# A change to a kernel

A Trainium2 kernel in Tile. Each change is traced through the code before it is run; then its result is given, and at the end why.

## The inputs

From the reference program:

~~~python
D_MODEL = 1024
BATCH = 1
SEQ = 1024
DEPTH = 1
CHUNK = 64
PLE_DIM = 256
ROPE_THETA = 10000.0
NORM_EPS = 1e-6
GLA_HEADS = 4
GLA_WIDTH = D_MODEL // 2
GLA_DK = GLA_WIDTH // 2 // GLA_HEADS
GLA_DV = GLA_WIDTH // GLA_HEADS
GLA_GATE_RANK = 16
GLA_GATE_NORM = 16.0
DIFF_HEADS = 4
DIFF_WIDTH = D_MODEL - GLA_WIDTH
DIFF_DV = DIFF_WIDTH // DIFF_HEADS
DIFF_DQK = DIFF_DV // 2
Q_BLOCK = 128
D_FF = 256 * ((8 * D_MODEL // 3 + 255) // 256)
CONV_W = 3
IN_SIZES = (GLA_HEADS * GLA_DK, GLA_HEADS * GLA_DK, GLA_WIDTH, GLA_WIDTH, GLA_GATE_RANK,
            DIFF_WIDTH, DIFF_WIDTH, DIFF_WIDTH)
IN_COLS = sum(IN_SIZES)
kernel_name = "hymba_gla_diffattn_convffn_ple"
_first_inputs = setup_inputs
_narrow_inputs = setup_inputs
~~~

The reference program's inputs, by name, type and shape:

~~~text
x: float32 [1, 1024, 1024]
p: float32 [1, 1, 1024, 256]
positions: int32 [1, 1024]
norm_mix: float32 [1, 1024]
w_in: float32 [1, 1024, 3088]
w_a_up: float32 [1, 16, 256]
b_a: float32 [1, 256]
gla_norm: float32 [1, 512]
lam_q1: float32 [1, 64]
lam_k1: float32 [1, 64]
lam_q2: float32 [1, 64]
lam_k2: float32 [1, 64]
diff_norm: float32 [1, 512]
w_out: float32 [1, 1024, 1024]
norm_ffn: float32 [1, 1024]
w_up: float32 [1, 1024, 5632]
conv_w: float32 [1, 3, 5632]
conv_b: float32 [1, 5632]
w_down: float32 [1, 2816, 1024]
norm_ple: float32 [1, 1024]
w_ple_gate: float32 [1, 1024, 1024]
w_ple_proj: float32 [1, 256, 1024]
norm_final: float32 [1024]
~~~

## The kernel

This version passes the check below. Parts that the changes do not touch are left out, as marked.

~~~python
import heapq
from contextlib import ExitStack
import concourse.bass as bass
import concourse.tile as tile
from concourse import mybir
from concourse.masks import make_identity
from concourse._compat import with_exitstack
F32 = mybir.dt.float32
F32R = mybir.dt.float32r
I32 = mybir.dt.int32
BF16 = mybir.dt.bfloat16
AF = mybir.ActivationFunctionType
ALU = mybir.AluOpType
AX = mybir.AxisListType
PSUM = bass.MemoryType.PSUM
P = 128
# ... lines 17 to 37 left out
T = 1024
D = 1024
KB = D // P
HALF = 512
# ... lines 42 to 60 left out
class Line:
# ... lines 62 to 65 left out
        self.done, self.held, self.alias = {}, {}, {}
    def op(self, eng, cols, fn, prio=2, after=(), delay=0.0, key=None):
        self.n += 1
        key = key or self.n
        o = [eng, 0.07 + cols * {"A": 0.00087, "V": 0.00104, "G": 0.0023}[eng], fn, prio, list(after), self.now + delay, key]
        self.place(o)
        return key
# ... lines 73 to 104 left out
    def need(self, *keys):
        for key in keys:
            while key not in self.done:
                if not self.next(1e9):
                    raise ValueError(key)
            self.now = max(self.now, self.done[key] + 0.1)
@with_exitstack
def kernel_body(ctx: ExitStack, tc: tile.TileContext, a, out, dbg=None):
# ... lines 113 to 120 left out
    def split(raw, hi, lo, lo_eng=None):
        act.copy(hi, raw)
# ... lines 123 to 125 left out
    wp = ctx.enter_context(tc.tile_pool(name="wp", bufs=2))
    xu = ctx.enter_context(tc.tile_pool(name="xu", bufs=16))
# ... lines 128 to 151 left out
    def after(ins):
# ... lines 153 to 158 left out
    def xt(shape, dt=F32R):
        wcnt[0] += 1
        return xu.tile(shape, dt, name=f"xt{wcnt[0]}", tag="xu")
    def raw_tile(src, shape):
        t = wp.tile(shape, F32, name=f"raw{wcnt[0]}", tag="raw")
        wcnt[0] += 1
        sp.dma_start(t, src)
        return t
    def load_w(src, shape, lo_eng=None, new=None):
        raw = raw_tile(src, shape)
        n = wcnt[0]
        if new is None:
            hi = wp.tile(shape, F32R, name=f"wh{n}", tag="w", bufs=8)
            lo = wp.tile(shape, F32R, name=f"wl{n}", tag="w", bufs=8)
        else:
            hi, lo = new(0), new(1)
# ... lines 175 to 185 left out
        while not all(k in line.done and line.done[k] + 0.2 <= line.now for k in keys):
            if next(fill, 1):
                line.need(*keys)
    with ExitStack() as ph:
        ph.enter_context(tc.manual_schedule(engines={pe.engine, act.engine, dve.engine, pool.engine}))
        r1 = ph.enter_context(tc.tile_pool(name="r1", bufs=1, side="right"))
        pd = ph.enter_context(tc.tile_pool(name="pd", bufs=2, space=PSUM))
        pm = ph.enter_context(tc.tile_pool(name="pm", bufs=1, space=PSUM))
        pn = ph.enter_context(tc.tile_pool(name="pn", bufs=1, space=PSUM))
        line = Line()
# ... lines 196 to 200 left out
        for h in range(2):
            for x in (xh, xl):
                x.append([xt([P, 2, HALF]) for _ in range(4)])
# ... lines 204 to 213 left out
        def prepare(k, delay=3.0, after=()):
# ... lines 215 to 219 left out
            hl = []
            wts.append(hl)
            def hi():
                for nm in ("wh", "wl"):
                    wcnt[0] += 1
                    hl.append(wp.tile(shape, F32R, name=f"{nm}{wcnt[0]}", tag="w", bufs=8))
                act.copy(hl[0], raw)
            k_ = line.op("A", T, hi, 2, after, delay)
            line.op("V", T, lambda: dve.tensor_sub(hl[1], raw, hl[0].bitcast(F32)), 2, (k_,), key=("wf", k))
        nf = [0]
        def fm(k, h, evict):
# ... lines 231 to 236 left out
            ps = pd.tile([P, HALF], F32, name="psd", tag="d")
# ... lines 238 to 245 left out
        with tc.tile_pool(name="st", bufs=1, side="right") as st:
# ... lines 247 to 261 left out
            def chunk(h, kp, ax, aw):
# ... lines 263 to 277 left out
                def weights(f, n, t, key):
                    k_ = line.op("A", n, lambda: act.copy(f(wh_), f(wraw)), 1, delay=t)
                    line.op("V", n, lambda: dve.tensor_sub(f(wl_), f(wraw), f(wh_).bitcast(F32)), 1, (k_,), key=key)
# ... lines 281 to 285 left out
                    line.op("V", HALF, lambda kb=kb, k2=k2: dve.scalar_tensor_tensor(
                        out=xs(xl[h], kb), in0=raw[:, k2], scalar=gmix[:, kb:kb + 1], in1=xs(xh[h], kb).bitcast(F32),
                        op0=ALU.mult, op1=ALU.subtract), 1, (k_,), key=("xl", h, kb))
# ... lines 289 to 299 left out
                    line.op("V", HALF, lambda: dve.tensor_add(acc[h], sq[0][:, 0], sq[0][:, 1]), 3, (k_,), key=("acc", h, 0))
                else:
                    k_ = line.op("V", HALF, lambda: dve.tensor_add(sq[0][:, 0], sq[0][:, 0], sq[0][:, 1]), 3, (k_,))
                    line.op("V", HALF, lambda: dve.tensor_add(acc[h], acc[h], sq[0][:, 0]), 3, (k_, ("acc", h, kp - 1)),
                            key=("acc", h, kp))
# ... lines 305 to 313 left out
            k_ = line.op("A", 200, lambda: act.copy(gaw[:, :, 0:16], gar), 3, delay=18.0)
            line.op("V", 200, lambda: dve.tensor_sub(gaw[:, :, 16:32], gar, gaw[:, :, 0:16].bitcast(F32)), 3, (k_,), key=("gaw",))
# ... lines 316 to 323 left out
            k_ = line.op("V", T, lambda: dve.tensor_copy(ang, angi), 5, delay=29.0)
# ... lines 325 to 337 left out
            k_ = line.op("V", T, lambda: dve.tensor_mul(sinr, sinr, rstd), 4, (k_,))
            line.op("V", T, lambda: dve.tensor_mul(cosr, cosr, rstd), 4, (k_,), key=("cos",))
# ... lines 340 to 373 left out
                        ("V", lambda: dve.scalar_tensor_tensor(out=tmp, in0=ms, scalar=EPS, in1=tmp, op0=ALU.add, op1=ALU.mult)),
                        ("V", lambda: dve.scalar_tensor_tensor(out=rs, in0=tmp, scalar=3.0, in1=rs, op0=ALU.subtract,
                                                               op1=ALU.mult)),
                        ("V", lambda: dve.tensor_scalar(out=rs, in0=rs, scalar1=-0.5, scalar2=None, op0=ALU.mult))):
# ... lines 378 to 385 left out
                k_ = line.op("V", 100, lambda: dve.tensor_copy(rtm[:, 4 * h:4 * h + 4], rtm_ps), 1)
# ... lines 387 to 390 left out
            def low_rank(h):
                line.need(("gaw",))
                ps = pd.tile([P, HALF], F32, name="psga", tag="d")
# ... lines 394 to 403 left out
                line.op("A", HALF, lambda: act.copy(alh[64:96], alr[0]), 3, (k_,), key=("al2", h))
                k_ = line.op("G", HALF, lambda: pool.tensor_copy(alh[0:32], alr[0]), 3, (k_,))
                line.op("V", HALF, lambda: dve.tensor_sub(alh[32:64], alr[0], alh[0:32].bitcast(F32)), 3, (k_, ("al2", h)),
                        key=("al", h))
            line.step(4.0)
            for h in range(2):
# ... lines 410 to 421 left out
                for i in range(4):
                    line.op("A", HALF, lambda tb=4 * h + i, i=i, g_ps=g_ps: act.copy(gv[:, tb], g_ps[i]), 1, key=("gv", 4 * h + i))
# ... lines 424 to 434 left out
                    line.op("V", HALF, lambda: dve.tensor_mul(z[:, cs], ps, rstd[:, cs]), 1, (("rs", h),), key=key)
# ... lines 436 to 442 left out
        with ExitStack() as gs:
            g = gs.enter_context(tc.tile_pool(name="g", bufs=1, side="right", reuse_waits="tile"))
            pa = gs.enter_context(tc.tile_pool(name="pa", bufs=1, space=PSUM))
            po = gs.enter_context(tc.tile_pool(name="po", bufs=2, space=PSUM))
# ... lines 447 to 455 left out
            def rotary(pr, qk, k):
                dst = (qs_d, ks_d)[qk]
                for h in range(2):
                    cs = slice(h * HALF, (h + 1) * HALF)
                    t = {}
                    def new(i, t=t):
                        t[i] = r1.tile([P, HALF], F32, name=f"rt{i}", bufs=(2, 1, 1, 2)[i])
                        return t[i]
                    def ev_a(ps, key, t=t, cs=cs, new=new):
                        k_ = line.op("V", HALF, lambda: dve.tensor_mul(new(0), ps, cosr[:, cs]), 1, (("cos",),))
                        line.op("V", HALF, lambda: dve.tensor_mul(new(1), ps, sinr[:, cs]), 1, (k_,), key=key)
                    def ev_b(ps, key, t=t, cs=cs, new=new):
                        k1 = line.op("V", HALF, lambda: dve.tensor_mul(new(2), ps, sinr[:, cs]), 1)
                        line.op("V", HALF, lambda: dve.tensor_mul(new(3), ps, cosr[:, cs]), 1, (k1,), key=key)
                        ka = line.op("G", HALF, lambda: pool.tensor_sub(t[0], t[0], t[2]), 1, (k1,))
                        kb_ = line.op("G", HALF, lambda: pool.tensor_add(t[3], t[3], t[1]), 1, (key,))
                        for x, i, k_ in ((0, 0, ka), (1, 3, kb_)):
                            r_ = {}
                            def hi(x=x, i=i, r_=r_):
# ... lines 475 to 480 left out
                                else:
                                    act.copy(r_["h"], t[i])
# ... lines 483 to 511 left out
            def decays(u):
# ... lines 513 to 528 left out
                    ka = line.op("A", HALF, lambda: act.activation(tile_("sa"), ps, AF.Abs, bias=ba[:, hp:hp + 1]), 1)
                    kb_ = line.op("V", HALF, lambda: dve.tensor_scalar(
                        out=tile_("sb"), in0=ps, scalar1=ba[:, hp:hp + 1], scalar2=0.0, op0=ALU.add, op1=ALU.min), 1)
# ... lines 532 to 534 left out
                    kb_ = line.op("V", HALF, lambda: dve.tensor_sub(t["sb"], t["sb"], t["sa"]), 1, (ka, kb_))
                    kb_ = line.op("V", T, lambda: dve.tensor_tensor_scan(tile_("bb", "sa"), rmask, t["sb"], 0.0,
                                                                         ALU.mult, ALU.add), 1, (kb_,))
                    k_eb = line.op("A", HALF, lambda: act.activation(tile_("eb", bufs=2), t["bb"], AF.Exp, scale=1.0 / 16), 1, (kb_,))
                    k_enb = line.op("A", HALF, lambda: act.activation(tile_("enb", bufs=2), t["bb"], AF.Exp, scale=-1.0 / 16), 1,
                                    (kb_,))
                    k_ed = line.op("V", HALF, lambda: dve.tensor_sub(
                        r3(tile_("ed", bufs=2)), r3(t["bb"])[:, :, CHUNK - 1:CHUNK].to_broadcast([P, 8, CHUNK]), r3(t["bb"])),
                        1, (kb_,))
# ... lines 544 to 547 left out
                    line.op("V", HALF, lambda: dve.tensor_mul(t["ed"], zk, t["ed"]), 1, (k_ed, ("zk", hp, h)), key=("kd", u))
                    line.op("V", HALF, lambda: dve.tensor_mul(tile_("kf", bufs=2), zk, t["enb"]), 1, (k_enb, ("zk", hp, h)),
                            key=("kf", u))
                    line.op("V", HALF, lambda: dve.tensor_mul(tile_("kbt", bufs=2), zk, t["eb"]), 1, (k_eb, ("zk", hp, h)),
                            key=("kbt", u))
                    line.op("V", HALF, lambda: dve.scalar_tensor_tensor(
                        out=t["eb"], in0=zq, scalar=0.125, in1=t["eb"], op0=ALU.mult, op1=ALU.mult), 1,
                        (("kbt", u), ("zq", hp, h)), key=("qf", u))
                    line.op("V", HALF, lambda: dve.scalar_tensor_tensor(
                        out=t["enb"], in0=zq, scalar=0.125, in1=t["enb"], op0=ALU.mult, op1=ALU.mult), 1,
                        (("kf", u), ("zq", hp, h)), key=("qb", u))
                def turned():
# ... lines 560 to 563 left out
                    def copy():
                        d["kdT"] = g.tile([P, 4, P], F32, name="kdT", bufs=2)
                        act.copy(d["kdT"], tp)
                    pm_last[:] = [line.op("A", HALF, copy, 1, key=("kdT", u))]
                return [(lambda: [("al", h), ("z", 0), *pm_last], psx), (lambda: [("kd", u), *pm_last], turned)]
            S = {0: None, 1: None}
            def mix(u, prev):
# ... lines 571 to 573 left out
                def scores(i):
# ... lines 575 to 584 left out
                    def fwd():
                        at[i] = g.tile([P, 2, P], F32, name="at", bufs=2)
                        act.copy(at[i], ap[:, :, 0])
# ... lines 588 to 593 left out
                def inner(i):
                    if i == 0:
                        o_ps.extend(po.tile([P, HALF], F32, name=f"o{e}", tag="o") for e in range(2))
# ... lines 597 to 600 left out
                def outer(c):
                    i, ci = divmod(c % 8, 2)
                    lc = slice(i * P + 64 * ci, i * P + 64 * ci + 64)
                    for e in range(2):
                        rr = slice(64 * e, 64 * e + 64)
                        mm(o_ps[e][:, lc], S[hp, c][rr], d["t"]["eb"][rr, lc], False, ci == 1)
                    line.step(0.2)
                def state(c):
# ... lines 609 to 615 left out
                    def upd():
                        Sn = g.tile([P, P], F32, name="S", bufs=4)
                        if c == 0:
                            dve.tensor_copy(Sn, ds)
                        else:
                            dve.scalar_tensor_tensor(out=Sn, in0=S[hp, c], scalar=d["dec"][:, c % 8:c % 8 + 1],
                                                     in1=ds, op0=ALU.mult, op1=ALU.add)
                        S[hp, c + 1] = Sn
                    line.op("V", 270, upd, 0, (("dec", u),) + ((("S", hp, c),) if c else ()), key=("S", hp, c + 1))
# ... lines 625 to 647 left out
                    k_ = line.op("V", HALF, lambda: dve.scalar_tensor_tensor(
                        out=on[0], in0=ms, scalar=EPS / 8, in1=on[0], op0=ALU.add, op1=ALU.mult), 1, (k_,))
                    pm_last[:] = [k_]
                    k_ = line.op("V", HALF, lambda: dve.scalar_tensor_tensor(
                        out=sq, in0=on[0], scalar=3.0, in1=sq, op0=ALU.subtract, op1=ALU.mult), 1, (k_,))
# ... lines 653 to 657 left out
                def add_state(c):
                    if c < c0 + 8 and c < NCH - 1:
                        add([("kdT", u), ("gvs", 4 * h + (c - c0) // 2)] + ([("S", hp, c)] if c else []), lambda: state(c))
                add([(x, u) for x in ("kf", "kbt", "qf", "qb")], lambda: scores(0))
                add_state(c0)
                for i in range(4):
# ... lines 664 to 667 left out
                    for ci in range(2):
                        c = c0 + 2 * i + ci
                        add_state(c + 1)
                        if c:
                            add([("S", hp, c)], lambda c=c: outer(c))
# ... lines 673 to 694 left out
        def yt(shape, dt=F32R):
            wcnt[0] += 1
            return yu.tile(shape, dt, name=f"yt{wcnt[0]}", tag="yu")
        def head_tile(hd, shape):
            return xt(shape) if hd % 2 else yt(shape)
        def stack(hd, src, parts, m):
            t = head_tile(hd, [P, T])
            if parts == (0, 1):
                pool.dma_start(t.bitcast(F32), src[m].rearrange("d x f t -> (d x f) t"))
            else:
                for d, part in enumerate(parts):
                    pool.dma_start(t.bitcast(F32)[64 * d:64 * d + 64],
                                   src[m, part].rearrange("x f t -> (x f) t"))
# ... lines 708 to 722 left out
        for hd in range(4):
            k = 12 + hd
            z, on = yt([P, T], F32), ctile([P, T], name="on")
            sp.dma_start(on, on_d[hd])
            if hd % 2 == 0:
                ogp = [[yt([P, 2, HALF]) for i in range(2)] for h in range(2)]
# ... lines 729 to 733 left out
                    line.op("V", HALF, lambda: dve.tensor_mul(z[:, cs], ps, rstd[:, cs]), 0, key=key)
# ... lines 735 to 741 left out
            k_ = line.op("V", T, lambda on=on, z=z: dve.tensor_mul(on, on, z), 3, (k_,))
            for h in range(2):
                hi_, lo_ = (ogp[h][i][:, hd % 2] for i in range(2))
                o_ = on[:, h * HALF:(h + 1) * HALF]
                k1 = line.op("A", HALF, lambda hi_=hi_, o_=o_: act.copy(hi_, o_), 3, (k_,))
                line.op("V", HALF, lambda hi_=hi_, lo_=lo_, o_=o_: dve.tensor_sub(lo_, o_, hi_.bitcast(F32)), 3, (k1,))
# ... lines 748 to 755 left out
    pd = ctx.enter_context(tc.tile_pool(name="pd2", bufs=2, space=PSUM, reuse_waits="tile"))
# ... lines 757 to 761 left out
    def proj2(h, sq_tile):
        hs_ = slice(h * HALF, (h + 1) * HALF)
        for q in range(4):
            hs[h].append((xt if h else yt)([P, 2, HALF], F32))
            sp.dma_start(hs[h][q], h1_d[h, q])
        for fb in range(KB):
# ... lines 768 to 771 left out
            ps = pd.tile([P, HALF], F32, name="psw2", tag="d")
# ... lines 773 to 795 left out
    def rooted(key, ms, rs, new):
        tmp = []
        def sqr():
            tmp.append(new())
# ... lines 800 to 818 left out
    def raws_up(n, new=None):
        for i in range(2):
            t = (new or dtile)((P, KB, P))
            sp.dma_start(t, a["w_up"][n + i * NJ])
            W.setdefault(n, {})["raw", i] = t
    def parted(n, name, src, shape, new, prio, after, delay):
        cols = shape[1] * shape[2]
        hl = []
        W[n][name] = hl
        def hi():
            hl.extend(new())
            act.copy(hl[0], src())
        k_ = line.op("A", cols, hi, prio, after, delay)
        line.op("V", cols, lambda: dve.tensor_sub(hl[1], src(), hl[0].bitcast(F32)), prio, (k_,), key=("w", name, n))
    def two(new):
        return lambda: (new([P, KB, P]), new([P, KB, P]))
    def prep_a(n, prio=3, delay=0.0, new=None, after=()):
        parted(n, "a", lambda: W[n]["raw", 0], (P, KB, P), two(new or yt), prio, after, delay)
    def prep_b(n, prio=3, after=(), delay=0.0):
        def new():
            t = dtile((P, 2, 4, P), F32R)
            return t[:, 0], t[:, 1]
        parted(n, "b", lambda: W[n]["raw", 1][:, 4:8], (P, 4, P), new, prio, after, delay)
    def prep_cd(n, prio=3, after=(), delay=0.0, tmp=None, new=None, late=()):
# ... lines 843 to 845 left out
        def s1():
            s_["c"] = tmp((P, KB, P))
            dve.tensor_add(s_["c"][:, 0:4], rv[:, 0:4], rv[:, 4:8])
        k_ = line.op("V", HALF, s1, prio, after, delay)
        k_ = k2 = line.op("V", HALF, lambda: dve.tensor_sub(s_["c"][:, 4:8], s_["c"][:, 0:4], rg[:, 0:4]), prio, (k_,), delay)
        parted(n, "c", lambda: s_["c"], (P, KB, P), two(new or wt), prio, (k_, *late), delay)
# ... lines 852 to 854 left out
        k_ = line.op("V", HALF, s3, prio, (k2,), delay)
        k_ = line.op("V", HALF, lambda: dve.tensor_sub(s_["d"][:, 4:8], rg[:, 4:8], s_["c"][:, 4:8]), prio, (k_,), delay)
        parted(n, "d", lambda: s_["d"], (P, KB, P), two(new or wt), prio, (k_, *late), delay)
# ... lines 858 to 860 left out
    with ExitStack() as ph:
# ... lines 862 to 864 left out
        po = ph.enter_context(tc.tile_pool(name="po2", bufs=1, space=PSUM, reuse_waits="tile"))
# ... lines 866 to 870 left out
        def load_split(src, shape, new, delay, store, key, prio=4, via=None, wait=None):
            if via:
                raw = via(shape, F32)
                sp.dma_start(raw, src)
            else:
                raw = raw_tile(src, shape)
            two = [lambda t: t[:, 0:HALF], lambda t: t[:, HALF:T]] if len(shape) == 2 else [lambda t: t[:, 0], lambda t: t[:, 1]]
            hl = []
            def do(f):
                if not hl:
                    hl.extend((new(shape), new(shape)))
                    store(*hl)
                act.copy(f(hl[0]), f(raw))
            for i, f in enumerate(two):
                mid = line.op("A", HALF, lambda f=f: do(f), prio, (wait,) if wait else (), delay + 0.5 * i)
                le, lo_ = ("G", pool) if key[0] in LOW else ("V", dve)
                line.op(le, HALF, lambda f=f: lo_.tensor_sub(f(hl[1]), f(raw), f(hl[0]).bitcast(F32)), prio, (mid,),
# ... lines 888 to 910 left out
        def score(w, hd, j, i, mp):
# ... lines 912 to 929 left out
            p = aq.tile([P, T if mp else W], F32, name=f"p{mp}", tag="p1" if mp else f"p{W}", bufs=1)
            tw = W * 0.001
            rs = sm.tile([P, 2], F32, name="rsum") if mp else None
            def exp():
                with after(tab2):
# ... lines 935 to 952 left out
        def turn(w, hd, j, kp):
# ... lines 954 to 965 left out
            k_ = line.op("A", wid, lambda: act.copy(th[:, 0:wid], tp[:, 0:wid]), 0)
# ... lines 967 to 992 left out
        def normed(hd, j, ms, osb, sq):
# ... lines 994 to 1017 left out
            k_ = line.op("A", 256, lambda: act.copy(oh[:, oc], osb), PRI[4], (k_,))
            line.op("V", 256, lambda: dve.tensor_sub(ol[:, oc], osb, oh[:, oc].bitcast(F32)), 3, (k_,), key=("n", hd, j))
            issued.add((hd, j))
        def load_part(h):
            load_split(a["w_ple_proj"][h], [P, 2, HALF], yt, DEL[0], lambda hi, lo: wpp.update({h: (hi, lo)}),
                       ("wpp", h), PRI[2], yt)
            load_split(a["pT"][h], [P, 2, HALF], yt, DEL[1], lambda hi, lo: pp.update({h: (hi, lo)}), ("pp", h), PRI[2],
# ... lines 1025 to 1029 left out
        def beside():
            wo = {}
            for tbs in ((0,), (1,), (2,), (3,), (4,), (5,), (6, 7)):
                line.need(*[("e", tb - 2) for tb in tbs if tb > 1])
                ps = [pd.tile([P, HALF], F32, name="pst", tag="d") for tb in tbs]
# ... lines 1035 to 1053 left out
            for h in range(2):
                r = residual(h, 0)
                for q in range(4):
                    for b in range(2):
                        fs = slice((2 * q + b) * P, (2 * q + b + 1) * P)
                        ps = pd.tile([P, HALF], F32, name="psw", tag="d")
# ... lines 1060 to 1077 left out
            for h, c in ((0, 0), (1, 0), (0, 1), (1, 1)):
                line.need(("pp", h), ("wpp", c))
                for q in (2 * c, 2 * c + 1):
                    r = wp.tile([P, 2, HALF], F32, name="ppo", tag="raw")
                    for b in range(2):
                        fs = slice((2 * (q % 2) + b) * P, (2 * (q % 2) + b + 1) * P)
                        ps = pd.tile([P, HALF], F32, name="psp", tag="d")
# ... lines 1085 to 1090 left out
                        def copy(h=h, q=q, b=b, ps=ps, r=r):
                            act.copy(r[:, b], ps)
                            if b:
                                sp.dma_start(pp_d[h, q], r)
                        line.op("A", 512, copy, PRI[6], key=("y", h, q, b))
# ... lines 1096 to 1100 left out
            for _ in proj2(0, lambda q: aq.tile([P, 2, HALF], F32, name="sq3", tag=("p1024", "p1")[q % 2])):
# ... lines 1102 to 1108 left out
            if ahead < len(steps):
                hd, j = steps[ahead]
                for i in range(2):
                    for mp in range(2):
                        items.append(((2 * j + i + 1) * 0.107, lambda i=i, mp=mp: score(ws[ahead], hd, j, i, mp)))
            fills = [(0.64, lambda: next(more, None))] * n
            m = max(len(items), 1)
            res = []
            for x in range(m):
                res += items[x:x + 1]
                res += fills[n * x // m:n * (x + 1) // m]
            return res
        def run(items):
            for _, f in items:
                f()
        def shares(items, weights):
            tot, acc, c, k = sum(x[0] for x in items), 0.0, 0.0, 0
            for wt in weights:
                acc += wt
                out_ = []
                while k < len(items) and (c + 0.5 * items[k][0] <= tot * acc / sum(weights) or acc >= sum(weights) - 1e-6):
                    c += items[k][0]
                    out_.append(items[k])
                    k += 1
                yield out_
            assert k == len(items)
        nsc = [0]
        om = po.tile([P, 2, 256], F32, name="oat")
        od = [[xt([P, T]) for i in range(2)]]
        load_head(1)
        run(work(FILL[0], 0))
        run(work(FILL[1], 1))
        last = None
        for n, (hd, j) in enumerate(steps):
            if n == 4:
                line.need(("e", 7))
                load_v(1, ROWS, NTB)
                od += [[xt([P, T]) for i in range(2)] for _ in range(3)]
                load_head(2)
                load_v(2)
            if n == 8:
                load_head(3)
                load_v(3)
            if n == 12:
                for k in range(4):
                    load_split(a["w_out"][(4 + k) * P:(5 + k) * P, :], [P, D], wt, WOD + WOS * k,
                               lambda hi, lo, k=k: wo2.update({k: (hi, lo)}), ("wo2", k), 5, yt)
            parts = shares(work(FILL[n + 2], n + 2), SHARE + [1.5] * j)
            line.need(line.alias[hd, j, 0], line.alias[hd, j, 1])
            nxt = turn(ws[n], hd, j, 0)
            run(next(parts))
            if last is not None:
                normed(*last)
            run(next(parts))
            if last is not None:
                line.need(("o", last[0], last[1]))
            for kp in range(j + 1):
                cur = nxt
                if kp < j:
                    line.need(("t", hd, j, kp))
                    nxt = turn(ws[n], hd, j, kp + 1)
                value(om[:, 0], hd, j, kp, *cur)
                if kp < j:
                    run(next(parts))
            last = (hd, j, om[:, 1], *squares(hd, j, om[:, 0]))
        run(work(FILL_END, len(steps)))
        normed(*last)
        for _ in more:
            pass
        line.need(("sq", 0, 3))
    ph = ctx.enter_context(ExitStack())
    fp = ph.enter_context(tc.tile_pool(name="fp", bufs=1, side="right", reuse_waits="tile"))
    cwt = fp.tile([P, 2 * NJ, 4], F32, name="cwt")
    sp.dma_start(cwt, a["conv"])
    dve.tensor_scalar(out=gfin, in0=gfin, scalar1=-0.5, scalar2=None, op0=ALU.mult)
    pu = tc.alloc_tile_pool(name="pu", bufs=5, space=PSUM, reuse_waits="tile")
    NP = 2
    def stile(shape=(P, T), dt=F32):
        wcnt[0] += 1
        return fp.tile(list(shape), dt, name=f"s{wcnt[0]}", tag="s", bufs=4)
    def dtile(shape=(P, T), dt=F32):
        wcnt[0] += 1
        return fp.tile(list(shape), dt, name=f"d{wcnt[0]}", tag="d", bufs=4)
    def operand(name, q, src, new, after, prio=1):
        hl = []
        U.setdefault(name, {})[q] = hl
        def hi():
            hl.extend((new([P, 2, HALF]), new([P, 2, HALF])))
            act.copy(hl[0], src())
        k_ = line.op("A", T, hi, prio, after)
        line.op("V", T, lambda: dve.tensor_sub(hl[1], src(), hl[0].bitcast(F32)), prio, (k_,), key=(name, q))
    def scaled(h, q, prio=1):
        k_ = None
        for b in range(2):
            fb = 2 * q + b
            k_ = line.op("V", HALF, lambda fb=fb: dve.scalar_tensor_tensor(
                out=hblk(h, fb), in0=hblk(h, fb), scalar=gffn[:, fb:fb + 1], in1=rstd[:, h * HALF:(h + 1) * HALF],
                op0=ALU.mult, op1=ALU.mult), prio, (("r", h),) + ((k_,) if k_ else ()), key=("x", h, q) if b else None)
    def sums():
        b11, b21, b12, b22 = hs[0][0:2], hs[0][2:4], hs[1][0:2], hs[1][2:4]
        t1 = {}
        for q in range(2):
            scaled(1, q, 0)
            def sub(q=q):
                t1[q] = xt([P, 2, HALF], F32)
                dve.tensor_sub(t1[q], b12[q], b11[q])
            line.op("V", T, sub, 0, (("x", 1, q),), key=("t1", q))
# ... lines 1216 to 1231 stand in the diff
                "P5": ("c", 0, "T1"), "P6": ("c", 4, "T2"), "P7": ("d", 0, "T3")}
    last_read = []
    def bank(key):
        if len(last_read) >= 5:
            line.need(last_read[-5])
        last_read.append(key)
        return pu.tile([P, HALF], F32, name="psu", tag="u")
    def product(n, name, ps, more=False):
        w, c, u = PRODUCTS[name]
        line.need(("w", w, n))
        wh, wl = W[n][w]
        for kb in range(4):
            line.need((u, kb // 2))
            uh, ul = U[u][kb // 2]
            for l, r, i in ((wh, uh, 0), (wh, ul, 1), (wl, uh, 2)):
                pe.matmul(ps, l[:, c + kb], r[:, kb % 2], start=(kb, i) == (0, 0) and not more, stop=(kb, i) == (3, 2),
                          skip_group_check=more)
            line.step(0.68)
        line.mark((name, n), line.now)
    S = {}
    def first_tile(n):
        S[n, 0] = stile()
    def evict1(n, x):
        def copy():
            first_tile(n)
            act.copy(S[n, 0][:, HALF:T], x)
        line.op("A", HALF, copy, 0, ((("cv", n - 2),) if n > 1 else ()) + ((("cg", n - 2),) if n > 1 else ()), key=("s1", n))
    def evict_c11(n, x):
        line.op("A", HALF, lambda: act.copy(S[n, 0][:, 0:HALF], x), 0, (("s1", n),), key=("C11", n))
    def add_to(n, i, lo, ps, key, after, src=None):
        def fn():
            if (n, i) not in S:
                S[n, i] = stile()
            o = S[n, i][:, lo:lo + HALF]
            j, l = src or (i, lo)
            dve.tensor_add(o, S[n, j][:, l:l + HALF], ps)
        line.op("V", HALF, fn, 0, after, key=key)
    def conv(n):
        c_ = {}
        last = 4 if n == NJ - 1 else 0
        def taps(i, name, after):
            blk = n + i * NJ
            def first():
                c_[i] = ctile([P, T])
                act.activation(c_[i], S[n, i], AF.Identity, scale=cwt[:, blk, 2:3], bias=cwt[:, blk, 3:4])
            k_ = line.op("A", T, first, 1 + last, after + ((("mul", n - 1),) if n else ()))
            for d in (1, 2):
                k_ = line.op("V", T * 1.05, lambda d=d: dve.scalar_tensor_tensor(
                    out=c_[i][:, d:T], in0=S[n, i][:, 0:T - d], scalar=cwt[:, blk, 2 - d:3 - d], in1=c_[i][:, d:T],
                    op0=ALU.mult, op1=ALU.add), 2 + last, (k_,), key=(name, n) if d == 2 else None)
        taps(1, "cv", (("C21", n), ("C22", n)))
        taps(0, "cg", (("C11", n), ("C12", n), ("U2", n)))
        k_ = line.op("A", T, lambda: act.activation(c_[0], c_[0], AF.Gelu_apprx_tanh), 1 + last, (("cg", n),))
        def mul():
            dve.tensor_mul(c_[0], c_[0], c_[1])
# ... lines 1287 to 1333 stand in the diff
        def copied(self, i, lo, ps, key, after=()):
            n = self.n
            def fn():
                if (n, i) not in S:
                    S[n, i] = stile()
                act.copy(S[n, i][:, lo:lo + HALF], ps)
            line.op("A", HALF, fn, 0, after, key=(key, n))
        def added(self, i, lo, ps, key, after):
            n = self.n
            def fn():
                o = S[n, i][:, lo:lo + HALF]
                dve.tensor_add(o, o, ps)
            line.op("V", HALF, fn, 0, after, key=(key, n))
        def p1(self):
# ... lines 1348 to 1354 stand in the diff
        def p6(self):
            n = self.n
            line.need(("s1", n))
            product(n, "P6", self.y, True)
            self.copied(0, HALF, self.y, "U2", (("s1", n),))
        def p2(self):
            n = self.n
            x = bank(("C11", n))
            product(n, "P2", x)
            self.added(0, 0, x, "C11", (("s1", n),))
        def p7(self):
            n = self.n
            line.need(("U2", n))
            product(n, "P7", self.y, True)
            self.copied(1, HALF, self.y, "U3", (("U2", n),))
        def c22(self):
            self.added(1, HALF, self.z, "C22", (("U3", self.n),))
        def p4(self):
            n = self.n
            line.need(("U3", n))
            product(n, "P4", self.y, True)
            self.copied(1, 0, self.y, "C21", (("U3", n),))
        def p3(self):
            n = self.n
            line.need(("C22", n))
            product(n, "P3", self.z, True)
            self.added(0, HALF, self.z, "C12", (("U2", n),))
            conv(n)
    G = {}
    def load_j(j, new_g, new_w, raw_g, delay):
        rg = raw_g()
        sp.dma_start(rg, g_d[j])
        rw = raw_like((P, D))
        sp.dma_start(rw, a["w_down"][j * P:(j + 1) * P, :])
        for key, raw, new in (("dw", rw, new_w), ("dg", rg, new_g)):
            hl = []
            G[key, j] = hl
            def hi(hl=hl, raw=raw, new=new):
                hl.extend((new([P, T], F32R), new([P, T], F32R)))
                act.copy(hl[0], raw)
            k_ = line.op("A", T, hi, 3, delay=delay)
            line.op("V", T, lambda hl=hl, raw=raw: dve.tensor_sub(hl[1], raw, hl[0].bitcast(F32)), 3, (k_,), key=(key, j))
    def down_mm(ps, j, h, fb, start, stop):
        line.need(("dg", j), ("dw", j))
        (gh, gl), (dh, dl) = G["dg", j], G["dw", j]
        hs_, fs = slice(h * HALF, (h + 1) * HALF), slice(fb * P, (fb + 1) * P)
        mm3(ps, dh[:, fs], dl[:, fs], gh[:, hs_], gl[:, hs_], start, stop)
        line.step(0.68)
    nb = [0]
    def down_add(h, fb, ps, key):
        line.op("V", HALF, lambda: dve.tensor_add(hblk(h, fb), hblk(h, fb), ps), 0, key=key)
    def down_group(js, first=False, then=None):
        jobs = [(h, fb) for h in range(2) for fb in range(KB)]
        if first:
            group, jobs = jobs[:5], jobs[5:]
            ps = {}
            for x in group:
                nb[0] += 1
                ps[x] = bank(("down", nb[0]))
            for j in js:
                for x in group:
                    down_mm(ps[x], j, *x, j == js[0], j == js[-1])
            for i, x in enumerate(group):
                down_add(*x, ps[x], ("down", nb[0] - 4 + i))
        for i, (h, fb) in enumerate(jobs):
            nb[0] += 1
            ps = bank(("down", nb[0]))
            for j in js:
                down_mm(ps, j, h, fb, j == js[0], j == js[-1])
            down_add(h, fb, ps, ("down", nb[0]))
            if then and i == 0:
                then()
    groups = [(6, 0), (3, 1), (6, 0), (3, 1), (2, 2), (2, 3)]
    js, j0 = [], 0
    for c, _ in groups:
        js.append(list(range(j0, j0 + c)))
        j0 += c
    low = lambda shape: xt(shape)
    def low_w(k):
        return wt if k < 4 else xt
    def load_group(i, raw_g, gap, part=slice(None)):
        kind = groups[i][1]
        for k, j in list(enumerate(js[i]))[part]:
            if kind == 0:
                load_j(j, xt, low_w(k), raw_g, gap * k)
            elif kind == 1:
                load_j(j, yt, yt if k == 0 else dtile, raw_g, gap * k)
            else:
                load_j(j, xt, xt if kind == 2 else wt, raw_g, gap * k)
    def squares_sum():
# ... lines 1445 to 1451 left out
        rooted(("r", 1), ms, rstd[:, HALF:T], lambda: stile()[:, 0:HALF])
        sums()
    prep_cd(0, 3, tmp=dtile, new=yt)
    prep_a(0, 3, new=xt)
    raws_up(1)
    prep_b(0, 4, (("w", "d", 0),))
    for n, _ in enumerate(proj2(1, lambda q: stile((P, 2, HALF)))):
        if n == 6:
# ... lines 1460 to 1463 left out
            rooted(("r", 0), ms, rstd[:, 0:HALF], lambda: stile()[:, 0:HALF])
            for q in range(4):
                scaled(0, q)
                operand(("B11", "B21")[q // 2], q % 2, lambda q=q: hs[0][q], yt, (("x", 0, q),), 2)
            prep_a(1, 4, 4.0, xt)
# ... lines 1469 to 1473 left out
    pairs = {n: Pair(n) for n in range(2, NJ)}
    for n in range(2, NJ):
        p = pairs[n]
        p.p1()
        if n == 2:
            p.p2()
        else:
            pairs[n - 1].p3()
        p.p6()
# ... lines 1483 to 1488 left out
        if n == 2:
            p.p5()
            p.p7()
        else:
            p.p2()
            p.p7()
            p.p5()
        p.c22()
        if n + 1 < NJ:
            prep_b(n + 1, 3, (), 3.0)
        p.p4()
    p.p3()
    load_group(0, dtile, 2.0, slice(2, None))
    for h in range(2):
        hs[h] = [yt([P, 2, HALF], F32) for _ in range(4)]
        for q in range(4):
            sp.dma_start(hs[h][q], h2_d[h, q])
    sgen = lambda: stile()
# ... lines 1507 to 1519 left out
    def gate_split(fb, delay=0.0):
        lo_eng = "G" if fb in GLO else "V"
        def do():
            if fb in (2, 3):
                hl = [dtile((P, KB, P), F32R) for _ in range(2)]
            elif fb in (4, 5):
                hl = [xt([P, KB, P]) for i in range(2)]
            else:
                wcnt[0] += 1
                hl = [wp.tile([P, KB, P], F32R, name=f"wg{wcnt[0]}_{i}", tag="w", bufs=8) for i in range(2)]
            wg[fb] = hl
            act.copy(hl[0], raws[fb])
# ... lines 1532 to 1535 left out
    def down_block(h, fb, gs, then=None):
# ... lines 1537 to 1542 left out
        ps = pg.tile([P, HALF], F32, name="psg", tag="g") if early else pd.tile([P, HALF], F32, name="psf", tag="d")
# ... lines 1544 to 1550 left out
    def last_down(h, fb):
        def then(k_):
            if fb % 2 == 0:
                vv[h].append(tuple((xt if h else yt)([P, 2, HALF]) for _ in range(2)))
# ... lines 1555 to 1559 left out
            if fb % 2:
                q = fb // 2
                st = norm.setdefault(h, {})
                def square():
                    st[q] = stile((P, 2, HALF))
# ... lines 1565 to 1579 left out
    def root(key, ms, rs, W):
        def ln():
            with after(last_table[0]):
# ... lines 1583 to 1586 left out
        def sqr():
            tmp.append(stile()[:, 0:W])
# ... lines 1589 to 1597 left out
    def gate(h, c0, c1, fb, st):
# ... lines 1599 to 1603 left out
        if fb % 2 == 0:
            st["pr", fb] = xt([P, 2, HALF], F32)[:, :, 0:W]
# ... lines 1606 to 1614 left out
    def added(h, c0, c1, fb, st, psg, gkey):
        W = c1 - c0
        end = (h, c1) == (1, HALF)
        o = hblk(h, fb)[:, c0:c1]
        rs = rstd[:, h * HALF + c0:h * HALF + c1]
        pr = st["pr", fb - fb % 2][:, fb % 2]
        sg = []
        def scale():
            sg.append(ctile([P, HALF])[:, 0:W])
            dve.tensor_mul(sg[0], psg, rs)
        def tanh():
            with after(last_table[0]):
                st["tanh"] = act.activation(sg[0], sg[0], AF.Tanh, scale=-0.25)
        def square():
            if fb == 0:
                st["acc"] = stile()[:, 0:W]
                act.activation(st["acc"], o, AF.Square)
            elif fb == KB - 1:
                dve.tensor_mul(sg[0], o, o)
            else:
                act.activation(sg[0], o, AF.Square)
        k_ = line.op("V", W, scale, 1, [("r", h, 0)] + free[-2:-1], key=gkey)
        k_ = line.op("A", W, tanh, 1, (k_, st["root"]))
        k_ = line.op("V", W, lambda: dve.scalar_tensor_tensor(out=sg[0], in0=sg[0], scalar=1.0, in1=pr,
                                                              op0=ALU.add, op1=ALU.mult), 1, (k_,))
        k_ = line.op("V", W, lambda: dve.scalar_tensor_tensor(out=o, in0=sg[0], scalar=0.5, in1=o,
                                                              op0=ALU.mult, op1=ALU.add), 1, (k_,))
        free.append(k_ if fb == 0 else ("a", h, c0, fb))
        k_ = line.op("V" if fb == KB - 1 else "A", W, square, 1, (k_,), key=("q", h, c0, fb))
        if fb and not (end and fb >= LASTQ):
            e = "V" if end or fb > 5 else "G"
            line.op(e, W, lambda: (dve if e == "V" else pool).tensor_add(st["acc"], st["acc"], sg[0]),
                    2, (k_, ("q", h, c0, fb - 1) if fb == 1 else ("a", h, c0, fb - 1)), key=("a", h, c0, fb))
        if end and fb >= LASTQ:
            st["last", fb] = sg
# ... lines 1650 to 1661 left out
    def finish(h, c0, c1, st):
        W = c1 - c0
        rs = rstd[:, h * HALF + c0:h * HALF + c1]
        def table():
            with after(st["tanh"]):
# ... lines 1667 to 1688 left out
    with tc.manual_schedule(engines={pool.engine}):
# ... lines 1690 to 1725 left out
        while ready:
            added(*ready.pop(0))
        for fb in range(4, KB):
            x = gate(*part, fb, st)
            added(*part, fb, st, *x)
        for part_n in PARTS[1:]:
            sn, ready = {}, []
            for fb in range(KB):
# ... lines 1734 to 1737 left out
                while fb >= LATE and ready:
                    added(*ready.pop(0))
# ... lines 1740 to 1751 left out
def layout(i):
# ... lines 1753 to 1771 left out
    conv = np.concatenate([np.asarray(i["conv_w"])[0], np.asarray(i["conv_b"])], axis=0)
    return {
# ... lines 1774 to 1783 left out
        "conv": c(conv.reshape(4, 44, 128).transpose(2, 1, 0)),
# ... lines 1785 to 1806 left out
~~~

## The check

Each version is built for the chip and then run in the instruction-level simulator with its race detector on. The run must end, and the outputs must be finite and agree with the reference within bounds. A version can fail by a data race, a semaphore race, a deadlock, NaN or inf, wrong values, a read of memory that it has not written, or a refusal by the build. The simulator fills memory that was never written with NaN and refuses most reads of bytes that still belong to an earlier tile. Tile gives a tile its slot at its first write; tiles of one tag take their slots in the order in which the code first writes them, while other ready work may be reordered; a deadlock over slots is found when the kernel is built. The race detector takes semaphore waits and drains, with what follows from them, as order. Queue order serves between TensorE's matmuls and transposes, except in the row-tile case below; on another engine it does not order a compute instruction's write after an earlier compute instruction's read, whatever the distance. It also counts as data races, when nothing orders them, two engines on one PSUM bank and 32-partition quadrant, reads included; two matmuls from different row tiles of one tiling mode into one bank and quadrant; and two Pool instructions in which different Q7 cores both read or both write the same 16 partitions, the cores being counted from each operand's start partition. A wait on an engine's compute instruction covers its earlier compute instructions. Most reads of SBUF or PSUM bytes last written under another tensor's name are refused, padding included.

## Change 1, to the kernel above

~~~diff
--- before.py
+++ after.py
@@ -1216,16 +1216,16 @@
             operand("T1", q, lambda q=q: t1[q], xt, (("t1", q),))
         for q in range(2):
             scaled(1, 2 + q, 2)
-            operand("B22", q, lambda q=q: b22[q], xt, (("x", 1, 2 + q),), 2)
+            line.op("V", T, lambda q=q: dve.tensor_sub(b12[q], b22[q], b12[q]), 2, (("t1", q), ("x", 1, 2 + q)), key=("t3", q))
+            line.op("V", T, lambda q=q: dve.tensor_add(b11[q], b12[q], b11[q]), 2, (("t3", q), ("B11", q)), key=("t2", q))
+            operand("T2", q, lambda q=q: b11[q], xt, (("t2", q), ("T1", 0), ("T1", 1)), 2)
         for q in range(2):
-            line.op("V", T, lambda q=q: dve.tensor_sub(b12[q], b22[q], b12[q]), 3, (("t1", q), ("x", 1, 2 + q)), key=("t3", q))
-            operand("T3", q, lambda q=q: b12[q], xt, (("t3", q), ("T1", 0), ("T1", 1)), 3)
+            operand("T3", q, lambda q=q: b12[q], xt, (("t3", q), ("T2", 0), ("T2", 1)), 3)
         for q in range(2):
-            line.op("V", T, lambda q=q: dve.tensor_add(b11[q], b12[q], b11[q]), 4, (("t3", q), ("B11", q)), key=("t2", q))
-            operand("T2", q, lambda q=q: b11[q], xt, (("t2", q), *[(n, i) for n in ("B22", "T3") for i in range(2)]), 4)
+            operand("B22", q, lambda q=q: b22[q], xt, (("t3", q), ("T3", 0), ("T3", 1)), 3)
         for q in range(2):
             line.op("V", T, lambda q=q: dve.tensor_sub(b21[q], b21[q], b11[q]), 5, (("t2", q), ("B21", q)), key=("t4", q))
-        done4 = [(n, i) for n in ("t4", "T2") for i in range(2)]
+        done4 = [(n, i) for n in ("t4", "B22") for i in range(2)]
         for q in range(2):
             operand("T4", q, lambda q=q: b21[q], yt, (*done4, *((("T4", 0), ("P3", 0), ("P7", 0)) if q else ())), 5)
     PRODUCTS = {"P1": ("a", 0, "B11"), "P2": ("a", 4, "B21"), "P3": ("d", 4, "B22"), "P4": ("b", 0, "T4"),
@@ -1287,47 +1287,28 @@
             sp.dma_start(g_d[n], c_[0])
         line.op("V", T, mul, 2 + last, (k_, ("cv", n)), key=("mul", n))
     def first_pairs():
-        ns, x, z, w, y = (0, 1), {}, {}, {}, {}
-        for n in ns:
-            x[n] = bank(("C11", n))
-            product(n, "P1", x[n])
-            evict1(n, x[n])
+        ps = [Pair(n) for n in range(2)]
+        for p in ps:
+            p.p1()
         squares_sum()
-        for n in ns:
-            line.need(("s1", n))
-            product(n, "P2", x[n], True)
-            evict_c11(n, x[n])
-        for n in ns:
-            z[n] = bank(("C12", n))
-            product(n, "P5", z[n])
-            def keep(n=n):
-                S[n, 1] = stile()
-                act.copy(S[n, 1][:, HALF:T], z[n])
-            line.op("A", HALF, keep, 0, key=("s5", n))
-        for n in ns:
-            line.need(("s5", n))
-            product(n, "P3", z[n], True)
-        for n in ns:
-            w[n] = bank(("C21", n))
-            product(n, "P7", w[n])
+        for p in ps:
+            x = pd.tile([P, HALF], F32, name="psu", tag="d")
+            product(p.n, "P2", x)
+            p.added(0, 0, x, "C11", (("s1", p.n),))
+        for p in ps:
+            p.p5()
+        for p in ps:
+            p.p6()
+        for p in ps:
+            p.p7()
+            p.c22()
         raws_up(2)
         prep_a(2, 4, 4.0)
         prep_cd(2, 4, (), 4.0)
-        for n in ns:
-            y[n] = pd.tile([P, HALF], F32, name="psu", tag="d")
-            product(n, "P6", y[n])
-            add_to(n, 0, HALF, y[n], ("U2", n), (("s1", n),))
-            def c22(n=n):
-                o = S[n, 1][:, HALF:T]
-                dve.tensor_add(o, o, S[n, 0][:, HALF:T])
-            line.op("V", HALF, c22, 0, (("U2", n), ("s5", n)), key=("c22", n))
-            add_to(n, 1, HALF, w[n], ("C22", n), (("c22", n),))
-        for n in ns:
-            line.need(("C22", n))
-            product(n, "P4", w[n], True)
-            add_to(n, 1, 0, w[n], ("C21", n), (("U2", n),), (0, HALF))
-            add_to(n, 0, HALF, z[n], ("C12", n), (("C21", n),))
-            conv(n)
+        for p in ps:
+            p.p3()
+        for p in ps:
+            p.p4()
     class Pair:
         def __init__(self, n):
             self.n = n
@@ -1348,7 +1329,7 @@
             n = self.n
             self.y = bank(("C21", n))
             product(n, "P1", self.y)
-            self.copied(0, 0, self.y, "s1", (("cv", n - 2), ("cg", n - 2)))
+            self.copied(0, 0, self.y, "s1", (("cv", n - 2), ("cg", n - 2)) if n > 1 else ())
         def p5(self):
             self.z = bank(("C12", self.n))
             product(self.n, "P5", self.z)
~~~

### Trace

1. The diff, hunk by hunk.
   - `sums`: t3, t2 and operand T2 move ahead. T3 follows T2, B22 follows T3, and `done4` names B22 instead of T2. It touches tag "xu" (T2, T3, B22), `hs` tiles b11, b12, b22 and the T4 operands in `yt`.
   - `first_pairs`: hand-written banks x, z, w, y give way to two `Pair` objects. P1 to P7 go through `self.y` and `self.z` (tag "u", 5 banks), and P2 goes into a `pd` tile (tag "d", 2 banks). `S[n, 0]` and `S[n, 1]` come from `stile`, 4 slots.
   - `p1`: the `after` of "s1" becomes empty for n < 2.

2. Algebra of the new first pairs. `p1` puts P1 in y and copies it to S[n,0][0:512]. P2 in its own bank is added there, giving C11 = P1+P2. `p6` adds P6 onto y, copied to S[n,0][512:1024] as U2. `p7` adds P7 onto y, copied to S[n,1][512:1024] as U3. `c22` adds z = P5, giving C22. `p3` adds P3 onto z and then adds z to U2, giving C12 = P1+P6+P5+P3. `p4` adds P4 onto y, giving C21 = U3+P4. These are the formulas that n >= 2 already uses. The values close.

3. Banks of tag "u". n=0 and n=1 take ("C21",0), ("C21",1), ("C12",0), ("C12",1). Pair 2's `p1` makes five with no wait. Its P2 calls `bank` at length 5 and needs ("C21",0). Its P5 needs ("C21",1). Both are the last readers of the y banks they guard. P2 for n=0,1 takes two "d" tiles, and their only reader is the "C11" add. No two open groups share a bank.

4. Matmuls against reads of one bank. P6 on y waits by `line.need(("s1", n))`, P7 by ("U2", n), P4 by ("U3", n), P3 on z by ("C22", n). P1 and P5 start with `start=True`, and the later ones use `more=True`, so they add where the bits are set. The Trainium skill's PSUM page says that a matmul without `first_mm` accumulates where the bit is set, and that VectorE and ScalarE accesses leave the bits alone. This holds here.

5. Does `conv(n)` from `p3` suffer because ("C21", n) is registered only later, in `p4`? Line's placing code is left out. The old T4 already names ("P3", 0) and ("P7", 0) before `line.mark` sets them, so keys that do not yet exist are held. The q=1 T4 needs P3 and P7 of n=0. The new order issues both before P4, so P4's wait for T4 can be met at that level.

6. Names and first writes. `Pair` is defined after `first_pairs` in the text, but it is looked up at the call. The call is in left-out lines; `pairs` is built just after them. S[n,0] is made in `copied` under "s1" before the adds, and S[n,1] under "U3" before C22. For n < 2 no earlier "cv" key exists, so the empty `after` is right.

7. Arithmetic of `sums`. t3 writes b12 = b22 - b12 after t1 has read b12. t2 writes b11 = b12 + b11 after operand B11 (and t1) have read b11. T2 reads b11 after t2. T3 reads b12 after t3, and B22 reads b22, which nothing overwrites. Values are right.

8. Slots of tag "xu". The pool has `bufs=16`, and each `xt` takes one slot. Holders around `sums`:
   - hs[1]: 4 tiles, since `proj2` appends `(xt if h else yt)` and h = 1. They are b12[0], b12[1], b22[0], b22[1].
   - a of n=0: 2; a of n=1: 2 (`new=xt`, and `prep_a(1, 4, 4.0, xt)`).
   - t1: 2. T1 hi and lo for q=0,1: 4.
   
   That makes 14. T2 q=0 takes slots 15 and 16. T2 q=1 takes those of t1, free once T1 is split.

9. T3 next. Live: hs[1] 4, a 4, T1 4, T2 4 = 16. T3 q=0 can take the two slots of a(0) after P2 of n=0, and T3 q=1 those of a(1) after P2 of n=1. P1 and P2 need only B11, B21 (both `yt`) and a, so they do not depend on T3. No cycle here.

10. B22 next. Once T3 is split, b12[0] and b12[1] are free, for t3, t2 and T3 have all read them. Live: T1 4, T2 4, T3 4, b22 2 = 14. B22 q=0 hi and lo take 15 and 16, then b22[0] is released after its `tensor_sub`.

11. B22 q=1. Live: T1 4 + T2 4 + T3 4 + B22 q=0 2 = 14, plus b22[1] = 15. The write `act.copy(hl[0], src())` gives hi the 16th slot. Then `dve.tensor_sub(hl[1], src(), hl[0].bitcast(F32))` first-writes lo, the 17th tile, while reading b22[1] and hi.

12. Can any of the 16 be released before that instruction? T1, T2 and T3 are read by P5, P6 and P7 for every n up to `NJ - 1`, and B22 q=0 by every P3. All a and t1 tiles are already counted as gone. b22[1] is released only when its last reader ends, and that reader is this same `tensor_sub`. P3 for n=0 needs ("B22", 1), so nothing behind it helps: the P3 readers of B22 q=0 cannot run, and the later products that would end T1's life come after P3 in the code. The instruction waits on its own completion.

13. Does the old order have the same count? It ended with T2, whose source b11 belongs to hs[0] and so to `yt`. For its last lo: T1 4, B22 4, T3 4, T2 4 = 16, with b12 and b22 gone. It fits exactly. Moving B22 last makes an `xt` source coexist with all sixteen results, one too many.

14. Weighing. The sums, bank waits and arithmetic close. The slot shortage of step 11 does not depend on timing: sixteen long-lived operands plus b22[1] need 17 slots of 16, so the build's slot allocation is expected to find the cycle. Forecast: a deadlock over tag "xu" at the second half of B22.

Verdict before the run: it deadlocks (chance of passing: 4 in 100).

### Result

The version deadlocked.

~~~text
DeadlockException: Deadlock detected!
Tile xt252_5384 (needed by I-5392, InstTensorTensor from kernel.py::1199) is waiting for a slot of tag 'xu' of pool 'xu' (bufs=16); all of that tag's slots are held by xt200_5009, xt237_5291, xt238_5292, xt239_5295, xt240_5296, xt241_5332, xt242_5333, xt243_5336, xt244_5337, xt245_5348, xt246_5349, xt247_5357, xt248_5358, xt249_5372, xt250_5373, xt251_5383.
If the tiles on a line above must be live at the same time, raise bufs= for their tag or give some of them another tag.
  line 1784, in kernel: with tile.TileContext(nc) as tc:
~~~

## Trying a fix

Steps 8 to 12 found this fault: `xt252_5384` is lo of `operand("B22", 1)`, `xt251_5383` its hi, and `xt200_5009` likely the source `b22[1]`. A repair can drop one tile; writing lo over its dead source does so without burdening `yu`.

~~~diff
--- before.py
+++ after.py
@@ -1190,9 +1190,9 @@
         wcnt[0] += 1
         return fp.tile(list(shape), dt, name=f"d{wcnt[0]}", tag="d", bufs=4)
-    def operand(name, q, src, new, after, prio=1):
+    def operand(name, q, src, new, after, prio=1, inplace=False):
         hl = []
         U.setdefault(name, {})[q] = hl
         def hi():
-            hl.extend((new([P, 2, HALF]), new([P, 2, HALF])))
+            hl.extend((new([P, 2, HALF]), src().bitcast(F32R) if inplace else new([P, 2, HALF])))
             act.copy(hl[0], src())
         k_ = line.op("A", T, hi, prio, after)
@@ -1223,5 +1223,5 @@
             operand("T3", q, lambda q=q: b12[q], xt, (("t3", q), ("T2", 0), ("T2", 1)), 3)
         for q in range(2):
-            operand("B22", q, lambda q=q: b22[q], xt, (("t3", q), ("T3", 0), ("T3", 1)), 3)
+            operand("B22", q, lambda q=q: b22[q], xt, (("t3", q), ("T3", 0), ("T3", 1)), 3, True)
         for q in range(2):
             line.op("V", T, lambda q=q: dve.tensor_sub(b21[q], b21[q], b11[q]), 5, (("t2", q), ("B21", q)), key=("t4", q))
~~~

With T1, T2 and T3 at 12 tiles, the two hi tiles and the two `b22` tiles make exactly 16, and no further slot is asked for. The subtraction follows t3 and the hi copy, so the source is dead. The risks are the build's view of an F32 tile as F32R, and a later slot or held-key fault around `conv` and T4 that the first stop hid; both look smaller than the chance of success. Chance of passing: 77 in 100.

The patched version was refused by the build.

~~~text
DOES NOT COMPILE: [INTERNAL_ERROR] [NCC_INLA001] Unhandled exception with message: === BIR verification failed ===
Reason: Instruction output is consumed by FP32r matmult I-5418 but is not rounded to FP32r
Instruction: I-5131
Opcode: TensorTensor
Instruction Source: (TensorTensor: I-5131)Source Kernel "kernel:"File "kernel.py",line 779
Output index: 0
Argument AP:
Access Pattern: [[1024,128],[1,512]]
Offset: 0
Memory Location: {xt199_5007}@SB<0,71104>(128x4096)#Internal DebugInfo: <xt199_5007||[128, 2, 512]>
[cut]
~~~

### A second try, on top of the first

The first fault no longer stops the build, but the patch fell short. The verifier requires every writer of bytes that an FP32r matmul reads to round to FP32r. `xt199_5007` is likely `b22[0]`: I-5131, at line 779 in `proj2`, writes it as plain F32, and I-5418 reads it as lo. Overwriting all of it later does not satisfy that rule, and rounding the source would change the values. So lo needs its own F32R tile, and with all four B22 tiles in `xu` the source must leave `xu` first: T1, T2, T3 at 12 plus four B22 tiles is 16. The `b11` tiles are F32, lie in `yu`, and are dead after T2 and t4. Copying `b22` there frees both `xu` slots without a new tile. T4 already waits for B22 through `done4`; t4 has to move ahead.

~~~diff
--- before.py
+++ after.py
@@ -1190,9 +1190,9 @@
         wcnt[0] += 1
         return fp.tile(list(shape), dt, name=f"d{wcnt[0]}", tag="d", bufs=4)
-    def operand(name, q, src, new, after, prio=1, inplace=False):
+    def operand(name, q, src, new, after, prio=1):
         hl = []
         U.setdefault(name, {})[q] = hl
         def hi():
-            hl.extend((new([P, 2, HALF]), src().bitcast(F32R) if inplace else new([P, 2, HALF])))
+            hl.extend((new([P, 2, HALF]), new([P, 2, HALF])))
             act.copy(hl[0], src())
         k_ = line.op("A", T, hi, prio, after)
@@ -1223,7 +1223,9 @@
             operand("T3", q, lambda q=q: b12[q], xt, (("t3", q), ("T2", 0), ("T2", 1)), 3)
         for q in range(2):
-            operand("B22", q, lambda q=q: b22[q], xt, (("t3", q), ("T3", 0), ("T3", 1)), 3, True)
+            line.op("V", T, lambda q=q: dve.tensor_sub(b21[q], b21[q], b11[q]), 3, (("t2", q), ("B21", q)), key=("t4", q))
         for q in range(2):
-            line.op("V", T, lambda q=q: dve.tensor_sub(b21[q], b21[q], b11[q]), 5, (("t2", q), ("B21", q)), key=("t4", q))
+            line.op("V", T, lambda q=q: dve.tensor_copy(b11[q], b22[q]), 3, (("t3", q), ("t4", q), ("T2", q)), key=("t5", q))
+        for q in range(2):
+            operand("B22", q, lambda q=q: b11[q], xt, (("t5", 0), ("t5", 1), ("T3", 0), ("T3", 1)), 3)
         done4 = [(n, i) for n in ("t4", "B22") for i in range(2)]
         for q in range(2):
~~~

Both `b22` tiles end with the copies, before any B22 tile is written, so the four new tiles bring `xu` to exactly 16. All matmul operands are again F32R tiles written by rounding instructions. The copies keep the values and take no slot; `b11` stays in `yu` until B22 is split, before T4 needs room. The risk is that `prep_a(2)` and T4 meet a fuller `yu`, whose size is not printed, or that the new pair order hides another fault. Chance of passing: 77 in 100.

The patched version passed the check.

The run confirms the slot count and the order of t4, the copies and B22, and shows that `yu` suffices; the patched version was not run on a chip. The patch cures the fault. It costs two added VectorE copies and lets B22 start only after both. Copying one tile alone was not tested. "every writer" is too wide, and so is "All matmul operands" written by rounding instructions: `stack` fills `F32R` tiles, likely matmul operands, by DMA through `t.bitcast(F32)`; the message concerns a `TensorTensor`. Line 779, which the message names, is among the left-out lines.

## Why change 1 failed

Step 8 gives the rule: a tag with `bufs=16` holds sixteen tiles, and a tile's slot is free only after its last access, here its last reader. The old order was protected because it split T2 last, from `b11`, a `yt` tile, so no source stood in `xu` beside the sixteen results. A second rule comes from the first try: a VectorE `TensorTensor` result that an FP32r matmul reads has to be rounded to FP32r, and a later rounded overwrite does not excuse an earlier plain F32 one.

On a chip. The build stops while the instructions are being ordered, so no program exists and nothing reaches a chip.

The trace in hindsight. The forecast was right, and steps 8 and 10 to 12 decided it by the true cause.

Step 12 is wrong in the reason that it gives for "the P3 readers of B22 q=0 cannot run". `product` calls `line.need((u, kb // 2))` inside its loop, so the kb=0 and kb=1 matmuls of P3 for n=0 need only `("B22", 0)` of B22. The slots stay held because later pairs read that operand too.

Step 5 rested on left-out placing code. The patched version keeps P3 before P4, with `conv(n)` called in `p3`, and keeps `("P3", 0)` and `("P7", 0)` in the waits of T4 for q=1. Its pass settles both doubts for the check, as it does the bank waits of steps 3 and 4.

To carry over. When operand splits are reordered in a full pool, count the slots at the first write of each low part, including the high part and a source drawn from the same tag, because that subtraction may be the source's last reader.
